# A change to a kernel

A Trainium2 kernel in raw Bass. Each change is traced through the code before it is run; then its result is given, and at the end why.

## The inputs

From the reference program:

~~~python
D_MODEL = 1024
BATCH = 1
SEQ = 128
DEPTH = 2
DEC_BATCH = 1
DEC_SEQ = 512
PAST_LEN = 128
GRID_W = 64
N_MIXERS = 2
N_RET_LAYERS = (DEPTH + 1) // 2
N_MLA_LAYERS = DEPTH // 2
RET_HEADS = 4
RET_DK = D_MODEL // RET_HEADS
RET_DV = 2 * RET_DK
RET_QK_WIDTH = RET_HEADS * RET_DK
RET_V_WIDTH = RET_HEADS * RET_DV
RET_CHUNK = 128
MLA_HEADS = 8
MLA_NOPE = 128
MLA_ROPE = 64
MLA_V = 128
MLA_Q_LORA = 384
MLA_KV_LORA = 256
ROPE_BASE = 10000.0
Q_BLOCK = 128
N_EXPERTS = 16
EC_CAPACITY_FACTOR = 2
EXPERT_FF = 1024
NORM_EPS = 1e-6
kernel_name = "hybrid_retention_mla_ec_diffusion_step"
~~~

The reference program's inputs, by name, type and shape:

~~~text
x_prompt: float32 [1, 128, 1024]
x_sample: float32 [1, 512, 1024]
state_ret_fwd: float32 [1, 1, 4, 256, 512]
state_ret_bwd: float32 [1, 1, 4, 256, 512]
cache_mla_ckv: float32 [1, 1, 128, 256]
cache_mla_krope: float32 [1, 1, 128, 64]
c: float32 [1, 1024]
c_ctx: float32 [1024]
ada_w: float32 [2, 1024, 6144]
ada_b: float32 [2, 6144]
norm_pre: float32 [2, 2, 1024]
norm_post: float32 [2, 2, 1024]
ret_w_in: float32 [1, 1024, 6144]
ret_decay_fwd: float32 [1, 4]
ret_decay_bwd: float32 [1, 4]
ret_w_out: float32 [1, 2048, 1024]
mla_w_in: float32 [1, 1024, 704]
mla_q_norm: float32 [1, 384]
mla_kv_norm: float32 [1, 256]
mla_w_q_b: float32 [1, 384, 1536]
mla_w_kv_b: float32 [1, 256, 2048]
mla_w_out: float32 [1, 1024, 1024]
moe_w_router: float32 [2, 1024, 16]
moe_w_gate: float32 [2, 16, 1024, 1024]
moe_w_up: float32 [2, 16, 1024, 1024]
moe_w_down: float32 [2, 16, 1024, 1024]
~~~

## The kernel

This version passes the check below. Parts that the changes do not touch are left out, as marked.

~~~python
from contextlib import ExitStack
import concourse.bass as bass
from concourse import mybir
F32 = mybir.dt.float32
F32R = mybir.dt.float32r
U32 = mybir.dt.uint32
ALU = mybir.AluOpType
ACT = mybir.ActivationFunctionType
AX = mybir.AxisListType.X
P = 128
D = 1024
KD = D // P
NLAT = 4
NT = 5
LAT = NLAT * P
TOK = NT * P
DEPTH = 2
ADA_CHUNKS = 12
ADA_FIRST = 4
HALF = 512
SLOT = 4096
HEADS = 4
DK, DV = 256, 512
NE = 16
PAIRS = NE // 2
# ... lines 26 to 28 left out
MH = 8
QL, KVL, ROPE = 384, 256, 64
# ... lines 31 to 36 left out
WSLOTS, HSLOTS = 8, 4
# ... lines 38 to 40 left out
RING = 5
# ... lines 42 to 44 left out
class Chain:
    def __init__(self, eng, sem):
        self.eng, self.sem, self.base, self.n = eng, sem, 0, 0
    def link(self, ins):
        self.n += 1
        ins.then_inc(self.sem, 1)
        self.eng.wait_ge(self.sem, self.base + self.n)
# ... lines 52 to 57 left out
def trunk(nc, a, o, STAGE=9):
    ctx = ExitStack()
    with ctx:
        def sb(name, shape, stack=None, dt=F32):
            return (stack or ctx).enter_context(nc.sbuf_tensor(name, shape, dt))
        def sem(name):
            return ctx.enter_context(nc.semaphore(name))
# ... lines 65 to 69 left out
        B1 = sb("B1", [P, NT, D])
        with ExitStack() as heads_memory:
            HTL = sb("HTL", [P, KD, TOK], heads_memory, F32R)
# ... lines 73 to 75 left out
        GATE = sb("GATE", [P, 2, D])
        IDENT = sb("IDENT", [P, P])
        ONES = sb("ONES", [P, P])
        ADA = sb("ADA", [P, DEPTH, 6, KD, 2])
# ... lines 80 to 85 left out
        ROWI = sb("ROWI", [P, PAIRS], dt=U32)
        SMALL = sb("SMALL", [P, 145])
        with ExitStack() as mixer_memory:
            W = sb("W", [P, 6, SLOT], mixer_memory)
# ... lines 90 to 97 stand in the diff
            HTH = sb("HTH", [P, KD, TOK], heads_memory, F32R)
            ADA_SUM1 = sb("ADA_SUM1", [P, 2, HALF], heads_memory)
# ... lines 100 to 105 stand in the diff
            ROUTE = sb("ROUTE", [P, 2, TOK], mixture_memory)
        with ExitStack() as mixture_memory:
            W_LO = sb("W_LO", [P, WSLOTS, UNIT], mixture_memory, F32R)
# ... lines 109 to 142 left out
        HT = B2[:].rearrange("p (k t) -> p k t", k=KD)
        YB2 = B2[:].rearrange("p (t d) -> p t d", t=NT)
        ps = ctx.enter_context(nc.psum_tensor("ps", [P, 8, HALF], F32))
# ... lines 146 to 207 left out
        flat = HTL[:].rearrange("p k t -> p (k t)")
# ... lines 209 to 219 left out
        take = carve(B1[:].rearrange("p t d -> p (t d)"), NLAT * D)
        XG = take(D)
        HID = take(D)
# ... lines 223 to 228 stand in the diff
        KVT = take(2, NK * P)
        take(2 * NK * P)
        KRD = take(2 * NK * P)[:, 0:NK * P].rearrange("p (t n) -> p t n", t=NK)
        RAB = take(2 * TOK)[:, 0:2 * HALF].rearrange("p (j n) -> p j n", j=2)
        RA, RB = RAB[:, 0], RAB[:, 1]
        VP = take(D)
        PR = take(2, LAT + P)
        PTP = take(P)
        KVG = take(KVL)
        CKC = take(KVL)
# ... lines 239 to 246 stand in the diff
        LATN = take(NT, WIN)
        QLT = take(3, TOK)
        take(4, TOK)
        QR = WLAST[:, 0:NT * HALF].rearrange("p (t n) -> p t n", t=NT)
        PT = WLAST[:, 0:NT * LAT].rearrange("p (t n) -> p t n", t=NT)
        OT = B2[:].rearrange("p (h t) -> p h t", h=MH)
        HT2 = [WLAST[:, 3520 + t * D:3520 + (t + 1) * D] for t in range(NLAT)] + [W[:, 2, 2304:2304 + D]]
        HT3 = REGION[:, 0:KD * TOK].rearrange("p (k t) -> p k t", k=KD)
# ... lines 255 to 268 left out
        rows_in, x_in, dec_in = sem("rows_in"), sem("x_in"), sem("dec_in")
        w_in = [sem(f"w_in{s}") for s in range(6)]
        const_ready = sem("const_ready")
        cols_tr, cols_ev = sem("cols_tr"), sem("cols_ev")
        ada_mm, ada_ev, ada_tr, ada_col = sem("ada_mm"), sem("ada_ev"), sem("ada_tr"), sem("ada_col")
        ada_ready = sem("ada_ready")
        ada2_in = [sem("ada2_in0"), sem("ada2_in1")]
        ada2_mac = sem("ada2_mac")
        x_back = sem("x_back")
# ... lines 278 to 284 stand in the diff
        slot_in = [sem(f"slot_in{s}") for s in range(WSLOTS)]
        slot_loads = [len(range(s, HEADS * HEAD_UNITS, RING)) if s < RING else 0 for s in range(WSLOTS)]
        ring_hi, ring_lo, ring_used = sem("ring_hi"), sem("ring_lo"), sem("ring_used")
        ht_hi, ht_lo, dif_ready, yt_lo = sem("ht_hi"), sem("ht_lo"), sem("dif_ready"), sem("yt_lo")
        decay_ready, dec_ready, y_rows = sem("decay_ready"), sem("dec_ready"), sem("y_rows")
        qk_mm, qk_ev, v_mm, v_ev = sem("qk_mm"), sem("qk_ev"), sem("v_mm"), sem("v_ev")
        sc_mm, sc_ev, kp_mm, kp_ev = sem("sc_mm"), sem("sc_ev"), sem("kp_mm"), sem("kp_ev")
        qx_ready, y_mm, g_mm, silg = sem("qx_ready"), sem("y_mm"), sem("g_mm"), sem("silg")
        var_ready, rsy_ready, yn_done = sem("var_ready"), sem("rsy_ready"), sem("yn_done")
        yt_mm, yt_ev, out_mm, out_acc = sem("yt_mm"), sem("yt_ev"), sem("out_mm"), sem("out_acc")
        st_mm, st_ev = sem("st_mm"), sem("st_ev")
        st_out = [sem(f"st_out{j}") for j in range(4)]
# ... lines 297 to 300 left out
        MA = {n: sem("att_" + n) for n in MLAN}
        def act_copy(out, in_, scale=1.0):
            return nc.scalar.activation(out, in_, ACT.Copy, scale=scale)
# ... lines 304 to 315 left out
        MS_ = {n: sem("mix_" + n) for n in MIXN}
        wr_in, rows_moved, xg_in = sem("wr_in"), sem("rows_moved"), sem("xg_in")
# ... lines 318 to 353 left out
        Q_BANKS, K_BANKS, V_BANKS, G_BANKS, S_BANKS = (2, 3, 6, 7), (4, 5, 0, 1), (2, 3, 6, 7, 0), (0, 1, 4, 5, 2), (1, 2, 3, 6)
        ST_BANKS = (6, 7, 4, 5)
        NORM_BANK = ((4, 6, 0, 4, 0), (4, 6, 4, 6, 4), (4, 6, 4, 6, 4), (0, 2, 0, 2, 0))
        LOGIT_BANK = (0, 6)
# ... lines 358 to 360 left out
        def _(sp):
            for e, w in enumerate(("ret_decay_fwd", "ret_decay_bwd")):
                sp.dma_start(LU[:, 4 * e:4 * e + 4], a[w].to_broadcast([P, 4])).then_inc(dec_in, 16)
# ... lines 364 to 367 left out
            sp.dma_start(W8[:, 2], ada_w[0, :, :, 0:HALF]).then_inc(w_in[2], 16)
# ... lines 369 to 372 left out
            for n in range(1, ADA_FIRST):
                sp.dma_start(W8[:, 2 + n], ada_w[0, :, :, n * HALF:(n + 1) * HALF]).then_inc(w_in[2 + n], 16)
# ... lines 375 to 388 left out
            def ring_load(h, n):
# ... lines 390 to 393 left out
                if N >= RING:
                    was, at = divmod(N - RING, HEAD_UNITS)
                    sp.wait_ge(*((out_mm, 2 * NT * (was + 1)) if at == HEAD_UNITS - 1 else (ring_used, (HEAD_UNITS - 1) * was + at + 1)))
                src, k = unit_source(h, n)
                sp.dma_start(RING_RAW[:, N % RING].rearrange("p (k n) -> p k n", k=k), src).then_inc(slot_in[N % RING], 16)
            def state_load(h):
                if h == HEADS:
                    return
# ... lines 402 to 407 stand in the diff
            sp.wait_ge(nt_xn, NT)
            for m in range(2):
                ada_load(0, m)
            for h in range(HEADS):
                for n in range(4):
                    ada_load(h, n + 2)
                    ring_load(h, n + RING)
                for n in range(4):
# ... lines 416 to 418 left out
                    ring_load(h, 4 + n + RING)
                for n in range(4):
                    ada_load(h, 12 + 3 * (n // 2) + n % 2)
# ... lines 422 to 427 stand in the diff
                ada_load(h + 1, 1)
                state_load(h + 1)
                for n in range(12, HEAD_UNITS):
                    ring_load(h, n + RING)
            sp.wait_ge(ada2_mac, 16 * NT * HEADS)
            sp.wait_ge(ada_tr, ADA_FIRST + NT * HEADS - 1)
            sp.dma_start(X[:, 0:3, :], a["x_sample"][0, 0:3 * P, :].rearrange("(t p) d -> p t d", p=P)).then_inc(x_back, 16)
            sp.wait_ge(yt_mm, NT * HEADS)
            sp.dma_start(X[:, 3, :], a["x_sample"][0, 3 * P:4 * P, :]).then_inc(x_in, 16)
            sp.dma_start(X[:, NLAT, :], a["x_prompt"][0]).then_inc(x_in, 16)
            def mix_load(layer, base, place, i, unit, fresh):
                e, w, q = unit
                if not fresh:
                    sp.wait_ge(MS_["used"], 2 * (layer * UNITS + base + i - WSLOTS + 1))
                src = a[("moe_w_gate", "moe_w_up", "moe_w_down")[w]][layer].rearrange("e (q k p) n -> e q p k n", p=P, k=2)
                if fresh and not layer and i == WSLOTS - 1:
                    sp.wait_ge(ada_tr, ADA_FIRST + NT * HEADS)
                slot = (place + i) % WSLOTS
                sp.dma_start(RAW_W[:, slot].rearrange("p (k n) -> p k n", k=2), src[bass.ds(e, 1)][0, q]).then_inc(slot_in[slot], 16)
            def store_rows(layer):
                for t in range(NLAT):
                    sp.wait_ge(nt_xn, NT * (2 * layer + 1) + t + 1)
                    sp.dma_start(xn_rows[t * P:(t + 1) * P, :], B1[:, t, :]).then_inc(rows_moved, 16)
# ... lines 451 to 457 left out
            def mix_turn(layer, p, first):
                base, place = first_unit(p, first)
                for i, unit in enumerate(turn_units(p, first)):
# ... lines 461 to 466 stand in the diff
                if layer:
                    sp.wait_ge(MS_["lg_mm"], layer)
                sp.dma_start(WR[:], a["moe_w_router"][layer].rearrange("(k p) e -> p k e", p=P)).then_inc(wr_in, 16)
                sp.wait_ge(*((MA["mo_mm"], 2 * NT) if layer else (out_mm, 2 * NT * HEADS)))
                mix_turn(layer, 0, True)
                with sp.Fori(1, PAIRS) as p:
# ... lines 473 to 478 stand in the diff
                for g in range(2):
                    sp.wait_ge(MS_["used"], 2 * (UNITS - WSLOTS + 2 * g + 2))
# ... lines 481 to 489 left out
                sp.dma_start(KVG, a["mla_kv_norm"].to_broadcast([P, KVL])).then_inc(MA["ctx_in"], 16)
                wo = a["mla_w_out"][0].rearrange("(g k p) n -> g p k n", p=P, k=4)
                wkv = a["mla_w_kv_b"][0].rearrange("(k p) (h n) -> p k h n", p=P, h=MH)
# ... lines 493 to 498 stand in the diff
                sp.wait_ge(MA["lat_ev"], NT)
                sp.dma_start(o["new_krope"][0, 0], LATN[:, NLAT, QL + KVL:WIN]).then_inc(stored, 16)
# ... lines 501 to 518 left out
        def _(pool):
# ... lines 520 to 523 left out
            nc.gpsimd.memset(ONES[:], 1.0).then_inc(const_ready, 1)
# ... lines 525 to 546 left out
            def ret_head(h, last):
                if h:
                    pool.wait_ge(sc_ev, NT * h)
                    nc.gpsimd.iota(DEC, [[1, 896]], base=-384, channel_multiplier=-1, **kw).then_inc(dif_ready, 1)
                for t in range(NT):
                    pool.wait_ge(var_ready, NT * h + t + 1)
                    chain.link(nc.gpsimd.tensor_tensor(RV[:, t:t + 1], MV[:, 2 * t + 1:2 * t + 2], EPSC, ALU.add))
                    nc.gpsimd.tensor_tensor(RSY[:, t:t + 1], RV[:, t:t + 1], NHALF[:, 0:1], ALU.pow).then_inc(rsy_ready, 1)
                    if last:
                        update_rstd(0, t - 3)
                        norm_rstd(1, t - 4)
# ... lines 558 to 638 left out
        def _(act):
# ... lines 640 to 647 left out
            act_copy(BCOL[:, 0, :], ps[:, 5, 0:48]).then_inc(cols_ev, 1)
            act_copy(BCOL[:, 1, :], ps[:, 6, 0:48]).then_inc(cols_ev, 1)
            act_copy(NCOL[:, 0:COND], ps[:, 4, 0:COND]).then_inc(cols_ev, 1)
            act_copy(NCOL[:, QN:COLS], ps[:, 4, QN:COLS]).then_inc(cols_ev, 1)
            def norm_squares(n, t, x_sem, x_needs):
                if 0 <= t < NT:
                    act.wait_ge(x_sem, x_needs)
                    nc.scalar.activation(B1[:, t, :], X[:, t, :], ACT.Square, accum_out=SSN[:, t:t + 1]).then_inc(nt_ss, 1)
            def split_hi(h, n):
# ... lines 657 to 659 left out
                act.wait_ge(slot_in[N % RING], 16 * (N // RING + 1))
                act_copy(RING_HI[:, N % RING], RING_RAW[:, N % RING]).then_inc(ring_hi, 1)
            for n in range(ADA_FIRST):
# ... lines 663 to 665 left out
                act_copy(AROW[:, n % 2, :], ps[:, n % 2, :]).then_inc(ada_ev, 1)
# ... lines 667 to 670 left out
            def norm_act_tile(n, layer, sub, t):
                act.wait_ge(nt_tr, 10 * n + 2 * t + 2)
                c = t // NLAT
                for k in range(4, 8):
                    last = nc.scalar.activation(normed(n, k, t), ps[:, NORM_BANK[n][t] + 1, (k - 4) * P:(k - 3) * P],
                                                ACT.Identity, scale=scale_col(layer, sub, k, c), bias=shift_col(layer, sub, k, c))
                last.then_inc(nt_eva, 1)
# ... lines 678 to 687 stand in the diff
                    if t:
                        act.wait_ge(ru_ss, NT * n + t)
                    nc.scalar.activation(squares, Y[:, t, :], ACT.Square, accum_out=SSU[:, t:t + 1]).then_inc(ru_ss, 1)
            split_hi(0, 1)
            act.wait_ge(ada_ready, 1)
            def tokens_hi(t):
# ... lines 694 to 696 left out
                act_copy(HTH[:, :, at], HT[:, :, at]).then_inc(ht_hi, 1)
# ... lines 698 to 709 left out
            def ret_head(h):
                last = h == HEADS - 1
                def projected(w):
                    if w and h:
                        act.wait_ge(yn_done, NT * h)
                    for m in range(2):
                        act.wait_ge(qk_mm, 4 * h + 2 * w + m + 1)
                        bank = (Q_BANKS, K_BANKS)[w][2 * m]
                        dst = (QT, KT)[w][:, m, :].rearrange("p (a n) -> p a n", a=2)
                        act_copy(dst, ps[:, bank:bank + 2, 0:QK_COLS], (1.0, DK ** -0.5)[w]).then_inc(qk_ev, 1)
# ... lines 720 to 735 left out
                nc.scalar.activation(KDEC[:, 1:2], TPOS[:, 1:2], ACT.Exp, scale=LG[:, h + 4:h + 5]).then_inc(dec_ready, 1)
# ... lines 737 to 742 stand in the diff
                split_hi(h, 10)
# ... lines 744 to 753 left out
                for t in range(1, NT + 1):
# ... lines 755 to 758 left out
                    act_copy(YT_HI[:, u % 2], ps[:, 4 + u % 2, :]).then_inc(yt_ev, 1)
# ... lines 760 to 766 left out
            def prompt_states(h):
                for j in range(4):
# ... lines 769 to 771 left out
                    act_copy(STATES[j], ps[:, ST_BANKS[j], :]).then_inc(st_ev, 1)
                    act.wait_ge(st_ev, 4 * h + j + 1)
                    dst = o[("state_fwd", "state_bwd")[j // 2]].rearrange("a b h (m p) e -> (a b h) m p e", p=P)
# ... lines 775 to 783 stand in the diff
            norm_act_tile(1, 0, 1, 0)
# ... lines 785 to 791 left out
            def latent_rows(t):
                act.wait_ge(MA["lat_mm"], t + 1)
                b = 2 * ((t + 1) % 2)
                act_copy(LATN[:, t, :], ps[:, b:b + 2, :].rearrange("p a n -> p (a n)")[:, 0:WIN]).then_inc(MA["lat_ev"], 1)
                act.wait_ge(MA["lat_ev"], t + 1)
                nc.scalar.activation(B1[:, t, 0:QL], LATN[:, t, 0:QL], ACT.Square, accum_out=LSS[:, 2 * t:2 * t + 1]).then_inc(MA["lat_ss"], 1)
                nc.scalar.activation(B1[:, t, QL:QL + KVL], LATN[:, t, QL:QL + KVL], ACT.Square, accum_out=LSS[:, 2 * t + 1:2 * t + 2]).then_inc(MA["lat_ss"], 1)
            def keys_turned(s):
                kt, bank = KV_ORDER[s], KV_BANK[s]
# ... lines 801 to 807 left out
                act_copy(KS[:, 0, kt * P:(kt + 1) * P], ps[:, bank, 2 * P:3 * P]).then_inc(MA["ks_hi"], 1)
            def mix_act(layer):
# ... lines 810 to 812 left out
                act_copy(LT[0:NE], ps[0:NE, at:at + 2, :].rearrange("p a n -> p (a n)")[:, 0:TOK]).then_inc(MS_["lt_ev"], 1)
                act.wait_ge(MS_["lgs"], b["lgs"] + 1)
                nc.scalar.activation(LGS, LGS, ACT.Exp).then_inc(MS_["ex"], 1)
                act_copy(PX_HI, B1[:, NLAT, :]).then_inc(MS_["ex"], 1)
                if not layer:
                    prompt_states(HEADS - 1)
                def split_hi(base, place, lo, hi):
                    for i in range(lo, hi):
                        slot = (place + i) % WSLOTS
                        act.wait_ge(slot_in[slot], 16 * (slot_loads[slot] + UNITS // WSLOTS * layer + (place + i) // WSLOTS + 1) + 2 * (base - place))
                        if place + i >= HSLOTS:
                            act.wait_ge(MS_["used"], b["used"] + 2 * (base + i - HSLOTS + 1))
                        act_copy(W_HI[:, (place + i) % HSLOTS], RAW_W[:, slot]).then_inc(MS_["hi"], 1)
# ... lines 826 to 833 left out
                def expert_out(e, odd, done, reused=True):
# ... lines 835 to 839 left out
                    act_copy(YE[:, odd, :].rearrange("p (a n) -> p a n", a=2), ps[0:ROWS, 4:6, :], GATES[0:ROWS, bass.ds(e, 1)]).then_inc(MS_["y_ev"], 1)
                def last_expert_out(odd, done):
                    act.wait_ge(MS_["zero"], b["zero"] + 2)
                    at, atp = 64 * odd, 64 + 32 * odd
                    if odd:
                        for half, of_half in enumerate((done - 7, done)):
                            act.wait_ge(MS_["used"], b["used"] + of_half)
                            act_copy(YE_HI[at:at + CAP, half * HALF:(half + 1) * HALF], ps[0:CAP, 4 + half, :], RG[at:at + CAP, 1, 0:1]).then_inc(MS_["y_ev"], 1)
# ... lines 848 to 852 left out
                def modulated(pair, ks=range(KD)):
                    act.wait_ge(MS_["xg_tr"], b["xg_tr"] + pair + 1)
                    act.wait_ge(MS_["xl"], b["xl"] + 2 * pair)
# ... lines 856 to 866 left out
                def split_tokens(pair, odd, done):
# ... lines 868 to 871 left out
                    act_copy(XET_HI[:, odd], XET[:, odd]).then_inc(MS_["xh"], 1)
# ... lines 873 to 875 left out
                if not layer:
                    for j in range(4):
# ... lines 878 to 883 stand in the diff
                    at = AHEAD
# ... lines 885 to 913 left out
                with act.Fori(2, PAIRS - 1) as p:
# ... lines 915 to 921 stand in the diff
                    update_squares(n, t, YB2, B1[:, t % NT, :], *((MS_["c_ev"], b["c_ev"] + t + 1) if t < NLAT else (MS_["cp_ev"], b["cp_ev"] + 1)))
# ... lines 923 to 941 left out
            def mla_act():
# ... lines 943 to 951 stand in the diff
                    for dst, lo, n in ((QS03, 0, 2), (QS45, 2, 1), (QS67, 3, 1)):
                        for r in range(2):
                            src = ps[r * ROPE:(r + 1) * ROPE, 4 + t % 2, lo * P:(lo + n) * P].rearrange("p (c t) -> p c t", c=n)
                            last = act_copy(dst[0:ROPE].rearrange("p (c r) n -> p r c n", r=2)[:, r, :, tok], src)
                    last.then_inc(MA["qs_hi"], 1)
                for t in range(NT):
                    act.wait_ge(MA["qr_mm"], t + 1)
                    act_copy(QR[:, t, :], ps[:, t % 4, :]).then_inc(MA["qr_ev"], 1)
# ... lines 960 to 963 left out
                for kt in range(NK):
                    for half in range(2):
                        act.wait_ge(MA["vv_mm"], 2 * kt + half + 1)
                        dst = B1[:, kt, half * HALF:(half + 1) * HALF] if kt < NT else VP[:, half * HALF:(half + 1) * HALF]
                        act_copy(dst, ps[:, 6 + half, :]).then_inc(MA["vv_ev"], 1)
# ... lines 969 to 980 left out
                def projected(h, n):
                    act.wait_ge(MA["kn_mm"], 2 * h + n + 1)
                    dst = (KN_HI, QN_HI)[n][:, h % 2, :]
                    act_copy(dst, ps[:, 2:4, :].rearrange("p a n -> p (a n)")[:, 0:(NK * P, TOK)[n]]).then_inc(MA["kn_hi"], 1)
                def split_out(h, t):
                    if (h, t) in WO_SPLITS:
# ... lines 987 to 990 left out
                        act_copy(WO_HI[g][:, k, :], WO_RAW[g][:, k, :]).then_inc(MA["wo_hi"], 1)
                def heads_hi(t, lo, hi):
                    act_copy(OT_HI[t][:, lo * P:hi * P].rearrange("p (h t) -> p h t", t=P), OT[:, lo:hi, t * P:(t + 1) * P]).then_inc(MA["ot_hi"], 1)
# ... lines 994 to 1047 left out
        def _(dve):
# ... lines 1049 to 1098 left out
            scale_gain(0, 0).then_inc(ada_ready, 1)
            dve.wait_ge(ada_ready, 1)
# ... lines 1101 to 1115 left out
            def ada_cols(h, t):
# ... lines 1117 to 1123 left out
                V_.tensor_tensor(cols, cols, BCOL[:, layer, at].unsqueeze(2).to_broadcast([P, 4, 2]), ALU.add).then_inc(ada_col, 1)
            def norm_dve_tile(n, layer, sub, t):
                dve.wait_ge(nt_tr, 10 * n + 2 * t + 1)
                c = t // NLAT
                for k in range(4):
                    last = V_.tensor_scalar(normed(n, k, t), ps[:, NORM_BANK[n][t], k * P:(k + 1) * P],
                                            scale_col(layer, sub, k, c), shift_col(layer, sub, k, c), ALU.mult, ALU.add)
                last.then_inc(nt_evd, 1)
# ... lines 1132 to 1150 stand in the diff
                dve.wait_ge(ht_hi, t + 1)
                at = slice(t * P, (t + 1) * P)
# ... lines 1153 to 1170 left out
            def ret_head(h):
# ... lines 1172 to 1231 left out
                for t in range(NT + 2):
# ... lines 1233 to 1249 left out
                    if t == 2 and final:
                        dve.wait_ge(ada_col, ADA_FIRST + NT * HEADS - 1)
                        scale_gain(0, 1)
                        gate_gain(0, 1).then_inc(ada_ready, 1)
# ... lines 1254 to 1270 left out
                    if t >= 2:
                        u = t - 2
                        dve.wait_ge(rsy_ready, NT * h + u + 1)
                        for half in range(2):
                            dve.wait_ge(out_mm, 2 * NT * h + 2 * u + half + 1)
                            dst, out = B1[:, u, half * HALF:(half + 1) * HALF], ps[:, 2 * (u % 2) + half, :]
                            if first:
                                V_.tensor_scalar(dst, out, RSY[:, u:u + 1], None, ALU.mult).then_inc(out_acc, 1)
                            else:
                                V_.scalar_tensor_tensor(dst, out, RSY[:, u:u + 1], dst, ALU.mult, ALU.add).then_inc(out_acc, 1)
# ... lines 1281 to 1288 stand in the diff
            norm_dve_tile(1, 0, 1, 3)
            update(0, 4, B1)
            ada_cols(HEADS - 1, 4)
            normalise(1, 4)
            norm_dve_tile(1, 0, 1, 4)
            def last_gains():
                dve.wait_ge(ada_col, ADA_FIRST + NT * HEADS)
                for sub in range(2):
                    scale_gain(1, sub)
                    gate_gain(1, sub).then_inc(ada_ready, 1)
# ... lines 1299 to 1326 left out
            def mix_dve(layer):
# ... lines 1328 to 1419 left out
                def accumulate(t, bank):
                    dve.wait_ge(MS_["c_mm"], b["c_mm"] + t + 1)
                    V_.tensor_tensor(YB2[:, t, :], ps[:, bank:bank + 2, :].rearrange("p a n -> p (a n)"), YB2[:, t, :], ALU.add).then_inc(MS_["c_ev"], 1)
                def accumulate_prompt(bank):
                    dve.wait_ge(MS_["cp_mm"], b["cp_mm"] + 1)
                    V_.tensor_tensor(YB2[:, NLAT, :], ps[:, bank:bank + 2, :].rearrange("p a n -> p (a n)"), YB2[:, NLAT, :], ALU.add).then_inc(MS_["cp_ev"], 1)
                def first_rows_modulated():
                    dve.wait_ge(MS_["xg_tr"], b["xg_tr"] + 1)
                    dve.wait_ge(MS_["xl"], b["xl"])
# ... lines 1429 to 1463 left out
                with dve.Fori(1, PAIRS - 1) as p:
# ... lines 1465 to 1471 stand in the diff
                def last_rows(t):
# ... lines 1473 to 1479 left out
                for t in range(NT):
# ... lines 1481 to 1494 left out
                    if not layer and t == 3:
# ... lines 1496 to 1502 stand in the diff
                keys_rest(2)
                latents_scaled(3)
# ... lines 1505 to 1511 stand in the diff
                V_.tensor_tensor(CKO, LATN[:, NLAT, QL:QL + KVL], KVG, ALU.mult).then_inc(MA["cko"], 1)
# ... lines 1513 to 1523 left out
                for t in range(NLAT):
# ... lines 1525 to 1528 left out
                    rotate(v(QR[:, t, :]), CS[:, 0, t, :].unsqueeze(1).to_broadcast([P, MH, ROPE]),
                           CS[:, 1, t, :].unsqueeze(1).to_broadcast([P, MH, ROPE]), v(RA), v(RB), None).then_inc(MA["qr_rot"], 1)
# ... lines 1531 to 1612 left out
        def _(pe):
            T = nc.tensor
            def mm(out, lhsT, rhs, first, last):
                return T.matmul(out, lhsT, rhs, start=first, stop=last)
            def tr(out, in_, n=P):
                return T.transpose(out, in_, IDENT[0:n, 0:n])
# ... lines 1619 to 1623 left out
            tr(ps[:, 4, 0:COLS], RAW[0:COLS, 0, :], COLS).then_inc(cols_tr, 1)
            tr(ps[:, 5, 0:48], RAW[0:48, 1, :], 48).then_inc(cols_tr, 1)
            tr(ps[:, 6, 0:48], RAW[0:48, 2, :], 48).then_inc(cols_tr, 1)
# ... lines 1627 to 1648 left out
            for n in range(ADA_FIRST):
# ... lines 1650 to 1659 left out
                    last = mm(ps[at, n % 2, :], COND32[:, k, :], W8[:, 2 + n, k, :], k < 4, k >= 4)
                last.then_inc(ada_mm, 1)
# ... lines 1662 to 1671 stand in the diff
            norm_pe_tile(0, 3)
            keep_busy(2, 1)
# ... lines 1674 to 1691 left out
            def ret_head(h):
# ... lines 1693 to 1712 left out
                for w in range(0 if h else 1, 2):
                    for k in range(KD):
                        if k % 4 == 0:
                            unit = ring_unit(2 * w + k // 4)
                        for m in range(2):
                            at = slice(k % 4 * DK + m * P, k % 4 * DK + (m + 1) * P)
                            for half in range(2):
                                to = slice(half * QK_COLS, (half + 1) * QK_COLS)
                                out = ps[:, (Q_BANKS, K_BANKS)[w][2 * m + half], 0:QK_COLS]
                                if k == 0 and h:
                                    if w == 0:
                                        pe.wait_ge(*((st_ev, 4 * h - 2) if m else (out_acc, 2 * NT * h - 2)))
                                    else:
                                        pe.wait_ge(*((out_acc, 2 * NT * h) if m else (st_ev, 4 * h)))
# ... lines 1727 to 1736 left out
                for k in range(KD):
                    if k % 2 == 0:
                        unit = ring_unit(4 + k // 2)
# ... lines 1740 to 1745 stand in the diff
                            pe.wait_ge(qk_ev, 4 * h + 2)
                        if k == 0 and t in (2, 3) and h:
# ... lines 1748 to 1751 left out
                        last = three(ps[:, V_BANKS[t], :], (HTH[:, k, tok], HTL[:, k, tok]), (unit[0][:, at], unit[1][:, at]), k == 0, k == KD - 1,
                                     k % 2 == 0 and t == 0)
                        if k == KD - 1:
                            last.then_inc(v_mm, 1)
                for t in range(NLAT):
                    if t:
                        pe.wait_ge(v_ev, NT * h + t)
                    for m in range(2):
# ... lines 1760 to 1764 left out
                for m in range(2):
                    last = mm(ps[:, 7, 0:P], KT[:, m, LAT:TOK], QT[:, m, LAT:TOK], m == 0, m == 1)
                last.then_inc(sc_mm, 1)
                for m in range(2):
                    last = tr(ps[:, 7, (m + 1) * P:(m + 2) * P], KT[:, m, LAT:TOK])
                last.then_inc(kp_mm, 1)
                for k in range(KD):
                    if k % 2 == 0:
                        unit = ring_unit(8 + k // 2)
                    if k == 6:
                        pe.wait_ge(sc_ev, NT * h + 4)
# ... lines 1776 to 1781 stand in the diff
                        last = three(ps[:, G_BANKS[t], :], (HTH[:, k, tok], HTL[:, k, tok]), (unit[0][:, at], unit[1][:, at]), k == 0, k == KD - 1,
# ... lines 1783 to 1785 left out
                def out(u):
# ... lines 1787 to 1790 left out
                    if u >= 2:
                        pe.wait_ge(out_acc, 2 * NT * h + 2 * (u - 1))
                    for c in range(4):
# ... lines 1794 to 1796 left out
                        for half in range(2):
                            to = slice(half * HALF, (half + 1) * HALF)
                            bank = ps[:, 2 * (u % 2) + half, :]
# ... lines 1800 to 1810 left out
                for t in range(NT + 2):
# ... lines 1812 to 1839 left out
                    if t >= 2:
# ... lines 1841 to 1843 left out
                        elif t == NT + 1:
                            pe.wait_ge(yt_lo, NT * HEADS)
                            norm_pe_tile(1, 0)
                            pe.wait_ge(yn_done, NT * HEADS)
                            norm_pe_tile(1, 1)
                        out(t - 2)
                if h < HEADS - 1:
# ... lines 1851 to 1862 stand in the diff
            pe.wait_ge(out_acc, 2 * NT * HEADS)
            def mix_pe(layer):
                b = {n: layer * v for n, v in per_layer.items()}
                n, bank, tokens = 2 * layer + 1, LOGIT_BANK[layer], (HT, HT3)[layer]
# ... lines 1867 to 1889 left out
                if not layer:
                    pe.wait_ge(ada_col, ADA_FIRST + NT * HEADS)
# ... lines 1892 to 1906 left out
                def prompt_rows(ks):
                    for k in ks:
                        bank = 4 + k // 2 if k < 4 else k // 2 - 2
# ... lines 1910 to 1961 left out
                def combine_prompt(bank, emptied):
# ... lines 1963 to 1966 left out
                    for half in range(2):
                        last = mm(ps[:, bank + half, :], CTP[:], YEP[:, half * HALF:(half + 1) * HALF], True, True)
# ... lines 1969 to 1971 left out
                pe.wait_ge(st_ev, 4 * HEADS)
                prompt_rows(range(0, 4))
                prompt_rows(range(4, KD))
# ... lines 1975 to 1980 stand in the diff
                    if not first:
                        pe.wait_ge(MS_["h"], b["h"] + 2 * p)
                    pe.wait_ge(MS_["xl"], b["xl"] + 2 * p + 1)
# ... lines 1984 to 1998 left out
                    pe.wait_ge(MS_["xl"], b["xl"] + 2 * p + 2)
# ... lines 2000 to 2006 left out
                        up(base, place, down_b, 1, 4, 16)
# ... lines 2008 to 2013 stand in the diff
                turn(0, True, False)
                with pe.Fori(1, PAIRS - 1) as p:
                    turn(p, False, False)
                turn(PAIRS - 1, False, True)
                base, place = first_unit(PAIRS, False)
                pe.wait_ge(MS_["t_lo"], b["t_lo"] + 2 * NE)
# ... lines 2020 to 2030 stand in the diff
            def mla_pe():
                base = [16 * n for n in BEFORE_MLA]
                def latents(t, n):
                    lo, hi = ((0, HALF), (HALF, WIN))[n]
# ... lines 2035 to 2042 left out
                def keys_turned(s):
                    kt, bank = KV_ORDER[s], KV_BANK[s]
# ... lines 2045 to 2047 left out
                    tr(ps[:, bank, 2 * P:3 * P], KRD[:, kt, :]).then_inc(MA["kv_tr"], 1)
                def turned(queries, keys):
                    pe.wait_ge(MA["ql_ev"], queries)
                    pe.wait_ge(MA["ks_hi"], keys)
                    pe.wait_ge(MA["ks_lo"], keys)
# ... lines 2053 to 2056 left out
                for t in range(NT):
# ... lines 2058 to 2065 left out
                    if t + 1 < NT:
                        if t == 3:
                            turned(2, 2)
                        norm_pe_tile(2, t + 1)
# ... lines 2070 to 2078 stand in the diff
                        queries_turned(1)
                        keys_turned(1)
                    if t == 3:
# ... lines 2082 to 2089 stand in the diff
                    pe.wait_ge(*((MA["qr_rot"], t + 1) if t < NLAT else (MA["qr_ev"], NT)))
                    if t >= 2:
                        pe.wait_ge(MA["qrt_ev"], t - 1)
                    for c in range(4):
                        last = tr(ps[:, 4 + t % 2, c * P:(c + 1) * P], QR[:, t, c * P:(c + 1) * P])
                    last.then_inc(MA["qrt_tr"], 1)
                for t in range(NT):
# ... lines 2097 to 2112 left out
                    if t == 3:
                        turned(NT, NK)
# ... lines 2115 to 2121 stand in the diff
                            pe.wait_ge(MA["vv_ev"], 2 * kt + half - 1)
                        for c in range(2):
# ... lines 2124 to 2160 left out
                def head_out(h, part):
                    if not part:
                        pe.wait_ge(MA["pt_ev"], NT * (h + 1) - 1)
                    bank = (4 if h == MH - 1 else 2) + part
# ... lines 2165 to 2277 left out
    for name, shape in _OUTS:
# ... lines 2279 to 2282 left out
~~~

## The check

Each version is built for the chip and then run in the instruction-level simulator with its race detector on. The run must end, and the outputs must be finite and agree with the reference within bounds. A version can fail by a data race, a semaphore race, a deadlock, NaN or inf, wrong values, a read of memory that it has not written, or a refusal by the build. The simulator fills memory that was never written with NaN and refuses most reads of bytes that still belong to an earlier tile.

## Change 1, to the kernel above

~~~diff
--- before.py
+++ after.py
@@ -90,8 +90,6 @@
             REGION = sb("REGION", [P, 8960], mixer_memory)
         with ExitStack() as heads_memory:
             RING_RAW = sb("RING_RAW", [P, RING, D], heads_memory)
-            sb("BEFORE_ROWS4", [P, RING * D + KD * TOK + 2 * HALF], heads_memory)
-            ROWS4 = sb("ROWS4", [P, 2, HALF], heads_memory)
         with ExitStack() as heads_memory:
             RING_LO = sb("RING_LO", [P, RING, D], heads_memory, F32R)
             RING_HI = sb("RING_HI", [P, RING, D], heads_memory, F32R)
@@ -100,6 +98,7 @@
             YT_HI = sb("YT_HI", [P, 2, HALF], heads_memory, F32R)
             YT_LO = sb("YT_LO", [P, 2, HALF], heads_memory, F32R)
             HEADS_F32 = sb("HEADS_F32", [P, 14336], heads_memory)
+            GROW0 = sb("GROW0", [P, 2, P], heads_memory)
         with ExitStack() as mixture_memory:
             RAW_W = sb("RAW_W", [P, WSLOTS, UNIT], mixture_memory)
             sb("BEFORE_ROUTE", [P, 12672], mixture_memory)
@@ -223,6 +222,9 @@
         XETP = take(KD, NE, CAPP)
         xn_rows = nc.dram_tensor("xn_rows", [LAT, D], F32).ap()
         mix_rows = nc.dram_tensor("mix_rows", [TOK, D], F32).ap()
+        gate_rows = nc.dram_tensor("gate_rows", [2, 4, D], F32).ap()
+        GROW13 = B1[:, NLAT, 0:2 * P].rearrange("p (c n) -> p c n", c=2)
+        GATE_COLS = ADA[:].rearrange("p l (s j) k c -> p (l s) j k c", j=3)[:, :, 2]
         YE = B2[0:ROWS, 2 * D:4 * D].rearrange("p (o d) -> p o d", o=2)
         ROWO = IDX[:, CAP:ROWS]
         take = carve(REGION, 8960)
@@ -239,8 +241,6 @@
         LSS, LMS, LRS = take(2 * NT), take(2 * NT), take(2 * NT)
         RMX, RNM, RSM, RRC = take(2), take(2), take(2), take(2)
         CKO = PR[:, 0, 0:KVL]
-        GATE_BANK = (6, 7, 6, 7)
-        DIAG = PR.rearrange("p a n -> p (a n)")[:, KVL:KVL + 2 * HALF].rearrange("p (j n) -> p j n", j=2)
         QL_BANK = (4, 4, 6, 4, 4)
         KV_ORDER, KV_BANK = (1, 2, 3, 0, 4, 5), (5, 5, 7, 7, 5, 5)
         take = carve(WLAST, 2 * SLOT)
@@ -278,7 +278,7 @@
         dve_chain, pool_chain = sem("dve_chain"), sem("pool_chain")
         nt_ss, nt_rstd, nt_xn, nt_tr = sem("nt_ss"), sem("nt_rstd"), sem("nt_xn"), sem("nt_tr")
         nt_evd, nt_eva = sem("nt_evd"), sem("nt_eva")
-        gate_diag, gate_mm, gate_ev = sem("gate_diag"), sem("gate_mm"), sem("gate_ev")
+        gate_tr, gate_ev, gate_saved, gate_in = sem("gate_tr"), sem("gate_ev"), sem("gate_saved"), sem("gate_in")
         ru_ss, ru_rstd, x_ready = sem("ru_ss"), sem("ru_rstd"), sem("x_ready")
         stored = sem("stored")
         s0_in = sem("s0_in")
@@ -402,6 +402,10 @@
                 sp.wait_ge(ada_mm, 4) if h == 0 else sp.wait_ge(y_mm, NT * h)
                 for e, st in enumerate(("state_ret_fwd", "state_ret_bwd")):
                     sp.dma_start(S0[:, e], a[st].rearrange("a b h (m p) e -> (a b h) p m e", p=P)[h]).then_inc(s0_in, 16)
+            def gates_save(rows, first, gates):
+                sp.dma_start(gate_rows[:, first:first + gates].rearrange("c g (k p) -> (g k) c p", p=P), rows).then_inc(gate_saved, 16)
+            def gates_load(n):
+                sp.dma_start(GATE[:], gate_rows[:, n, :].unsqueeze(0).to_broadcast([P, 2, D])).then_inc(gate_in, 16)
             for n in range(RING):
                 ring_load(0, n)
             state_load(0)
@@ -422,6 +426,12 @@
                     if n % 2:
                         ada_load(h, 14 + 3 * (n // 2))
                     ring_load(h, 8 + n + RING)
+                if h == 1:
+                    sp.wait_ge(gate_ev, 1)
+                    gates_save(GROW0[0:KD], 0, 1)
+                if h == 2:
+                    sp.wait_ge(gate_saved, 16)
+                    gates_load(0)
                 ada_load(h, 18)
                 ada_load(h, 19)
                 ada_load(h + 1, 0)
@@ -461,6 +471,9 @@
                     if first and i == WSLOTS:
                         store_rows(layer)
                     mix_load(layer, base, place, i, unit, first and i < WSLOTS)
+                    if first and not layer and i == WSLOTS + 1:
+                        sp.wait_ge(gate_ev, 2)
+                        gates_save(GROW13[0:3 * KD], 1, 3)
                 if first:
                     clear_rows(layer)
             def mix_all(layer):
@@ -473,6 +486,9 @@
                     mix_turn(layer, p, False)
                 for q in range(4):
                     mix_load(layer, 24 * PAIRS - 4, 20, q, (NE - 1, 2, q), False)
+                sp.wait_ge(gate_saved, 32)
+                sp.wait_ge(MS_["xl"], 2 * PAIRS * (layer + 1))
+                gates_load(2 * layer + 1)
                 sum_back(layer)
             def mla_loads():
                 wi = a["mla_w_in"][0].rearrange("(g k p) n -> g p k n", p=P, k=4)
@@ -493,6 +509,7 @@
                 sp.wait_ge(x_ready, 2 * NT)
                 for c in range(2):
                     sp.dma_start(WV_[:, c], wkv[:, c, :, P:2 * P]).then_inc(w_in[4], 16)
+                gates_load(2)
                 sp.wait_ge(MA["lat_mm"], NT)
                 for c in range(2):
                     sp.dma_start(WK_[:, c], wkv[:, c, :, 0:P]).then_inc(w_in[0], 16)
@@ -678,10 +695,9 @@
             def norm_act(n, layer, sub):
                 for t in range(NT):
                     norm_act_tile(n, layer, sub, t)
-            def gates_act(n, quarters=range(4), banks=range(4)):
-                for j in quarters:
-                    act.wait_ge(gate_mm, 4 * n + j + 1)
-                    act_copy(GATE[:, j // 2, (j % 2) * HALF:(j % 2 + 1) * HALF], ps[:, banks[j], :]).then_inc(gate_ev, 1)
+            def gates_act(n, rows, bank):
+                act.wait_ge(gate_tr, n)
+                act_copy(rows, ps[0:rows.shape[0], bank, 0:2 * P].rearrange("p (c n) -> p c n", c=2)).then_inc(gate_ev, 1)
             def update_squares(n, t, Y, squares, ready, needs):
                 if 0 <= t < NT:
                     act.wait_ge(ready, needs)
@@ -737,6 +753,8 @@
                 split_hi(h, 7)
                 split_hi(h, 8)
                 split_hi(h, 9)
+                if h == 1:
+                    gates_act(1, GROW0[0:KD], 1)
                 for t in range(NT):
                     act.wait_ge(v_mm, NT * h + t + 1)
                     act_copy(V[:, t, :], ps[:, V_BANKS[t], :]).then_inc(v_ev, 1)
@@ -775,9 +793,7 @@
                     act.dma_start(dst[h, j % 2], STATES[j]).then_inc(st_out[j], 16)
             def ret_squares(t):
                 update_squares(0, t, B1, CROSS.rearrange("p a n -> p (a n)"), out_acc, 2 * NT * (HEADS - 1) + 2 * (t + 1))
-            ret_head(0)
-            gates_act(0)
-            for h in range(1, HEADS):
+            for h in range(HEADS):
                 ret_head(h)
             ret_squares(3)
             norm_squares(1, 2, x_ready, 3)
@@ -878,6 +894,8 @@
                         act.wait_ge(st_out[j], 16 * HEADS)
                 split_tokens(0, 0, None)
                 split_tokens(0, 1, None)
+                if not layer:
+                    gates_act(2, GROW13[0:3 * KD], 4)
                 def turn(p, first, last, odd_reused=True):
                     base, place = first_unit(p, first)
                     up_a, down_b, up_b, down_a = turn_parts(first)
@@ -915,7 +933,6 @@
                     turn(p, False, False)
                 turn(PAIRS - 1, False, True)
                 split_hi(*first_unit(PAIRS, False), AHEAD, DOWN)
-                gates_act(2 * layer + 1)
                 last_expert_out(1, 2 * UNITS)
                 n = 2 * layer + 1
                 def squares(t):
@@ -943,9 +960,7 @@
                 latent_rows(NT - 2)
                 keys_turned(3)
                 keys_turned(4)
-                gates_act(2, (0, 1), GATE_BANK)
                 latent_rows(NT - 1)
-                gates_act(2, (2, 3), GATE_BANK)
                 def rotary_hi(t):
                     act.wait_ge(MA["qrt_tr"], t + 1)
                     tok = slice(t * P, (t + 1) * P)
@@ -1132,19 +1147,11 @@
             def norm_dve(n, layer, sub):
                 for t in range(NT):
                     norm_dve_tile(n, layer, sub, t)
-            def gates_dve(n, layer, sub, diag, quarters=range(4)):
-                for j in quarters:
-                    if j >= 2:
-                        dve.wait_ge(gate_mm, 4 * n + j - 1)
-                    for q in range(4):
-                        k = 4 * (j % 2) + q
-                        last = V_.tensor_scalar(diag[:, j % 2, q * P:(q + 1) * P], IDENT[:], ADA[:, layer, 3 * sub + 2, k, j // 2:j // 2 + 1], None, ALU.mult)
-                    last.then_inc(gate_diag, 1)
             def update(n, t, Y):
                 if 0 <= t < NT:
                     dve.wait_ge(ru_rstd, NT * n + t + 1)
                     if t == 0:
-                        dve.wait_ge(gate_ev, 4 * (n + 1))
+                        dve.wait_ge(gate_in, 16 * (n + 1))
                     chain.link(V_.scalar_tensor_tensor(Y[:, t, :], Y[:, t, :], RSTDU[:, t:t + 1], GATE[:, t // NLAT, :], ALU.mult, ALU.mult))
                     V_.tensor_tensor(X[:, t, :], X[:, t, :], Y[:, t, :], ALU.add).then_inc(x_ready, 1)
             def tokens_lo(t):
@@ -1281,8 +1288,6 @@
             ret_head(0)
             dve.wait_ge(ada_col, ADA_FIRST + 2)
             gate_gain(0, 0).then_inc(ada_ready, 1)
-            dve.wait_ge(ada_ready, 2)
-            gates_dve(0, 0, 0, ROWS4)
             for h in range(1, HEADS):
                 ret_head(h)
             norm_dve_tile(1, 0, 1, 2)
@@ -1465,7 +1470,6 @@
                     turn(p, False, False)
                 turn(PAIRS - 1, False, True)
                 split_lo(*first_unit(PAIRS, False), AHEAD, DOWN)
-                gates_dve(n, layer, 1, HID.rearrange("p (j n) -> p j n", j=2))
                 odd_expert_out_lo(0)
                 odd_expert_out_lo(1)
                 dve.wait_ge(rows_moved, SUMMED * (layer + 1))
@@ -1496,7 +1500,6 @@
                         queries_turned(0)
                         keys_rest(0)
                         latents_scaled(1)
-                        gates_dve(2, 1, 0, DIAG, (0, 1))
                 dve.wait_ge(x_ready, NT * (n + 1))
             def mla_dve():
                 queries_turned(2)
@@ -1505,7 +1508,6 @@
                 keys_rest(3)
                 queries_turned(3)
                 keys_rest(4)
-                gates_dve(2, 1, 0, DIAG, (2, 3))
                 latents_scaled(4)
                 dve.wait_ge(MA["lat_n"], NT)
                 dve.wait_ge(MA["ctx_in"], 16 * 5)
@@ -1662,10 +1664,10 @@
                 if 1 <= n < ADA_FIRST - 1:
                     ada_columns(n - 1)
             ada_columns(ADA_FIRST - 1)
-            def gates_pe(n, diag, quarters=range(4), banks=range(4)):
-                for j in quarters:
-                    pe.wait_ge(gate_diag, 4 * n + j + 1)
-                    mm(ps[:, banks[j], :], ONES[:], diag[:, j % 2, :], True, True).then_inc(gate_mm, 1)
+            def gates_turned(first, gates, bank):
+                for c in range(2):
+                    last = tr(ps[0:gates * KD, bank, c * P:(c + 1) * P], GATE_COLS[:, first:first + gates, :, c])
+                last.then_inc(gate_tr, 1)
             norm_pe_tile(0, 2)
             pe.wait_ge(ada_col, ADA_FIRST)
             keep_busy(2, 2)
@@ -1740,6 +1742,9 @@
                     if k in (2, 6):
                         pe.wait_ge(*((qk_ev, 4 * h + 4) if k == 2 else (ada_col, ADA_FIRST + NT * h + 1)))
                         ada_columns2(h, k // 4)
+                    if k == 4 and h == 1:
+                        pe.wait_ge(ada_ready, 2)
+                        gates_turned(0, 1, 1)
                     at = slice(k % 2 * HALF, (k % 2 + 1) * HALF)
                     for t in range(NT):
                         if k == 0 and t == 0:
@@ -1776,6 +1781,8 @@
                         ada_columns2(h, 2)
                     at = slice(k % 2 * HALF, (k % 2 + 1) * HALF)
                     for t in range(NT):
+                        if k == 0 and t == 1 and h == 1:
+                            pe.wait_ge(gate_ev, 1)
                         if k == 0:
                             pe.wait_ge(*((v_ev, NT * h + 5), (sc_ev, NT * h + 1), (ada_col, ADA_FIRST + NT * h + 2), (ada_col, ADA_FIRST + NT * h + 2), (sc_ev, NT * h + 2))[t])
                         tok = slice(t * P, (t + 1) * P)
@@ -1851,12 +1858,7 @@
                     pe.wait_ge(yt_lo, NT * (h + 1))
                     prompt_state(2)
                     prompt_state(3)
-            ret_head(0)
-            pe.wait_ge(st_ev, 4)
-            pe.wait_ge(out_acc, 2 * NT)
-            gates_pe(0, ROWS4)
-            pe.wait_ge(gate_ev, 4)
-            for h in range(1, HEADS):
+            for h in range(HEADS):
                 ret_head(h)
             norm_pe_tile(1, 2)
             norm_pe_tile(1, 3)
@@ -1975,6 +1977,9 @@
                 gather(0)
                 keep_busy(3, 4)
                 pe.wait_ge(MS_["xp_ev"], b["xp_ev"] + 2)
+                if not layer:
+                    pe.wait_ge(ada_ready, 5)
+                    gates_turned(1, 3, 4)
                 def turn(p, first, last):
                     base, place = first_unit(p, first)
                     up_a, down_b, up_b, down_a = turn_parts(first)
@@ -2008,6 +2013,8 @@
                     pe.wait_ge(MS_["t_lo"], b["t_lo"] + 4 * p + 2)
                     if not first:
                         pe.wait_ge(MS_["y_ev"], b["y_ev"] + 2 * p)
+                    if first and not layer:
+                        pe.wait_ge(gate_ev, 2)
                     down(base, place, up_b, 0, 4)
                     hidden_tr(2 * p + 1)
                     down(base, place, up_b, 4, 2 * DOWN)
@@ -2020,11 +2027,8 @@
                 pe.wait_ge(MS_["y_lo"], b["y_lo"] + 1)
                 for i in range(KD):
                     down_half(base, place, 0, i)
-                    if i % 2:
-                        gates_pe(2 * layer + 1, HID.rearrange("p (j n) -> p j n", j=2), (i // 2,))
                 for i in range(KD):
                     down_half(base, place, 1, i)
-                pe.wait_ge(gate_ev, 4 * (2 * layer + 2))
                 for t in range(NLAT):
                     combine(t, LAST_BANK[t], 0 if t < 3 else 1)
                 combine_prompt(LAST_BANK[NLAT], 2)
@@ -2070,9 +2074,6 @@
                     if t >= 2:
                         queries_turned((0, 2, 3)[t - 2])
                         keys_turned((0, 2, 4)[t - 2])
-                    if t == 4:
-                        turned(3, 4)
-                        gates_pe(2, DIAG, (0, 1), GATE_BANK)
                     latents(t, 1).then_inc(MA["lat_mm"], 1)
                     if t == 2:
                         turned(1, 1)
@@ -2082,8 +2083,6 @@
                         turned(3, 3)
                         pe.wait_ge(MA["ctx_in"], 16 * 5)
                         keys_turned(3)
-                pe.wait_ge(gate_ev, 10)
-                gates_pe(2, DIAG, (2, 3), GATE_BANK)
                 for s in (2, 3):
                     pe.wait_ge(w_in[s], base[s] + 16)
                 def rotary_tr(t):
@@ -2115,7 +2114,6 @@
                     if t >= 2:
                         rotary_tr(t - 2)
                 pe.wait_ge(w_in[4], base[4] + 32)
-                pe.wait_ge(gate_ev, 12)
                 for kt in range(NK):
                     for half in range(2):
                         if kt >= 1:
~~~

### Trace

1. The hunks in order.
 - SBUF: BEFORE_ROWS4 and ROWS4 go; GROW0 [P,2,128] is added to the heads stack after HEADS_F32.
 - Names: DRAM gate_rows [2,4,1024]; GROW13 on B1[:, 4, 0:256]; GATE_COLS on ADA; GATE_BANK and DIAG go.
 - Semaphores: gate_diag and gate_mm go; gate_tr, gate_saved and gate_in come; gate_ev stays, now with two counts.
 - SP: gates_save at h==1 and in the first mixture turn; gates_load 0 at h==2, 1 and 3 in mix_all, 2 in mla_loads.
 - ACT: gates_act copies transposed rows, at h==1 after split_hi(h, 9) and after split_tokens(0, 1, None) in layer 0; the old calls go.
 - DVE: gates_dve goes; update waits on gate_in.
 - PE: gates_turned into bank 1 (V loop, h==1, k==4) and bank 4 (layer 0, before the turns); waits on gate_ev in the G loop and in the first turn; the old gates_pe and their gate_ev waits go.

2. Shapes. ADA is [P,2,6,8,2], with element strides 96, 16, 2, 1. Splitting 6 into s,j gives s stride 48, and l stride 96 = 2*48, so (l s) merges. `[:, :, 2]` leaves [P,4,8,2]. For gates=3 the transpose input is [P,3,8] at fixed c, with output 24 rows by 128 columns. The output starts at partition 0 in fp32, and two c blocks fill 256 columns of one bank. The gates_save pattern has g stride 1024 = 8*128, so (g k) merges to 24 rows, matching GROW13[0:24]. The operands are legal for PE, ACT and DMA: only ACT reads the PSUM, and the DMAs touch SBUF and DRAM.

3. Does the gate index agree with its consumer? The flat index is 2*layer+sub. update n=0,1,2,3 needs gates 0,1,2,3, and SP loads 0, 1 (mix_all(0)), 2 (mla_loads), 3 (mix_all(1)). gate_in reaches 16, 32, 48, 64, and `dve.wait_ge(gate_in, 16 * (n + 1))` asks for the same values. Each row holds D as (k p), so column k, partition p lands at k*128+p. Index c is kept, as GATE[:, c] was before.

4. Are the GATE overwrites ordered? Load 1 follows `MS_["xl"]` at 16, which depends on mixture token work printed after update 0 on DVE. Load 2 follows `sp.wait_ge(x_ready, 2 * NT)`, and each x_ready increment follows the chained read of GATE. Load 3 follows xl at 32, after update 2. DRAM reads follow gate_saved 16 for gate 0 and 32 for gates 1 to 3. The two saves are separated by the wait at 16, so their increments do not mix.

5. ada_ready counts: 1 scale_gain(0,0); 2 gate_gain(0,0); 3 gate_gain(0,1); 4 and 5 in last_gains. The PE wait of 2 in head 1 covers gate 0, and 5 covers gates 1 to 3. Both agree.

6. Can head 1 deadlock? PE at V k==4 waits ada_ready 2, given by DVE after ret_head(0). ACT passes split_hi 7, 8, 9 first; slot reuse at distance 5 needs units 2, 3, 4 used, and unit 4 is used at V k=0,1, before k==4. ACT then waits gate_tr 1, which PE gives without needing any V copy. SP reaches its gate_ev wait only after ring_load(1, 16), which needs unit 11 used, later than PE's own gate_ev wait. No cycle appears.

7. Bank 1 around the head 1 transpose. K_BANKS = (4,5,0,1), so bank 1 holds K, m=1, half 1. At V k==2 PE waits `qk_ev, 4 * h + 4` = 8, so K is out before `gates_turned(0, 1, 1)` at k==4. V_BANKS = (2,3,6,7,0) avoid bank 1. The banks of ada_columns2 are left out. The transpose itself starts on an emptied bank as far as the printed lines show.

8. Who next writes bank 1? S_BANKS = (1,2,3,6), with the score loop between V and G:
 `for t in range(NLAT): if t: pe.wait_ge(v_ev, NT * h + t)`, then `for m in range(2):`.
 The guards match reuse: t=1 is bank 2, freed by v_ev 6 (V tile 0); t=2 is bank 3, freed by v_ev 7; t=3 is bank 6, freed by v_ev 8. t=0 is bank 1 and has no wait. The matmul lines are left out, but G confirms the use: G_BANKS[1] = 1 waits `sc_ev, NT * h + 1`, the first score's evacuation. So score 0 writes bank 1 before G t=1.

9. Is ACT's read of bank 1 ordered before score 0? The new `pe.wait_ge(gate_ev, 1)` stands in the G loop at k==0, t==1, after all scores. The waits between PE's k==4 and score 0 have to supply the order otherwise.
 - ring_unit(6) and ring_unit(7) need splits that ACT issues before gates_act (it has split 7, 8 and 9 by then).
 - At k==6, `ada_col, ADA_FIRST + NT * h + 1` comes from DVE's ada_cols; no printed line makes it depend on gate_ev or on anything ACT does after gates_act.
 - The qk_ev waits concern earlier ACT work.
 - v_ev, which ACT raises after gates_act, is first awaited at t=1 of the scores, already past score 0.
 So ACT may sit on split_hi(1, 9), waiting for its load, while PE finishes V and starts score 0. ACT's read ps[0:8, 1, 0:256] and PE's write of bank 1 share the quadrant. The Trainium skill's PSUM page says any two engines on one bank and quadrant must be separated, with no arbitration by the hardware. Besides a collision, the gate rows could be replaced by scores. The G wait comes too late to protect the copy; this is an unordered pair.

10. Mixture: bank 4 is written after `xp_ev` +2, when the prompt rows in banks 4 and 5 have been evacuated. The next visible use is the down product into 4:6, guarded by `gate_ev, 2` before `down(base, place, up_b, 0, 4)`. ACT issues gates_act(2) before turn(0), and PE gives gate_tr before its own turn, so no cycle.

11. GROW13 overlays B1 tile 4. ACT read it for PX_HI, which PE's prompt rows use, and PE's prompt-row work is over by xp_ev. The later squares into B1 tile 4 follow the sum-back transfers, which SP issues after `gate_saved, 32`. The other mixture carve covers only tiles 0 to 3. GROW0 is saved at h==1 with gate_saved awaited at h==2, long before mixture memory is reused.

12. Weighing. Shapes, indices, DRAM ordering, GATE reuse and bank 4 hold. The remaining fault is bank 1 in head 1: the ACT copy of gate 0 against PE's first score matmul, with the only direct wait placed after the scores. The omitted score lines could hold another wait, but the printed `if t:` guard excludes t=0. Wrong values would need a bad interleaving, whereas the missing order holds on every schedule, so a race report is expected first.

Verdict before the run: it fails with a data race (chance of passing: 12 in 100).

### Result

The version was refused by the build.

~~~text
AssertionError: matmul: the stationary operand (lhsT) lowers to [[192, 128], [48, 3], [2, 8]], which must be a [K, M] pattern with exactly one free dimension (got 3 dims including the partition dim); slice or rearrange lhsT so its free dims merge (the compiler back end: "RHS AP can only have one free dimension")
  line 2244, in _: mix_pe(0)
  line 1982, in mix_pe: gates_turned(1, 3, 4)
  line 1669, in gates_turned: last = tr(ps[0:gates * KD, bank, c * P:(c + 1) * P], GATE_COLS[:, first:first + gates, :, c])
  line 1620, in tr: return T.transpose(out, in_, IDENT[0:n, 0:n])
~~~

## Trying a fix

The message shows [48, 3], [2, 8] for the stationary operand: three gates 48 elements apart, eight columns two apart. Since 8 * 2 = 16, not 48, they cannot merge, contrary to step 2. The change's three-gate `GATE_COLS` slice causes this; the one-gate slice has one free dim. A repair needs one constant step. Columns 40 to 95 of a merged (l j k) axis have step 2 and put seven vectors on 56 PSUM rows. Saving them as DRAM rows 3 to 9 leaves gate n at row 3n, with one DMA and unchanged semaphore counts; separate transposes would need aligned output partitions and more copies. Step 9's bank 1 fault is mended too: the `gate_ev` wait moves before score 0.

~~~diff
--- before.py
+++ after.py
@@ -223,7 +223,7 @@
         xn_rows = nc.dram_tensor("xn_rows", [LAT, D], F32).ap()
         mix_rows = nc.dram_tensor("mix_rows", [TOK, D], F32).ap()
-        gate_rows = nc.dram_tensor("gate_rows", [2, 4, D], F32).ap()
+        gate_rows = nc.dram_tensor("gate_rows", [2, 10, D], F32).ap()
         GROW13 = B1[:, NLAT, 0:2 * P].rearrange("p (c n) -> p c n", c=2)
-        GATE_COLS = ADA[:].rearrange("p l (s j) k c -> p (l s) j k c", j=3)[:, :, 2]
+        GATE_COLS = ADA[:].rearrange("p l j k c -> p (l j k) c")
         YE = B2[0:ROWS, 2 * D:4 * D].rearrange("p (o d) -> p o d", o=2)
         ROWO = IDX[:, CAP:ROWS]
@@ -406,5 +406,5 @@
                 sp.dma_start(gate_rows[:, first:first + gates].rearrange("c g (k p) -> (g k) c p", p=P), rows).then_inc(gate_saved, 16)
             def gates_load(n):
-                sp.dma_start(GATE[:], gate_rows[:, n, :].unsqueeze(0).to_broadcast([P, 2, D])).then_inc(gate_in, 16)
+                sp.dma_start(GATE[:], gate_rows[:, 3 * n, :].unsqueeze(0).to_broadcast([P, 2, D])).then_inc(gate_in, 16)
             for n in range(RING):
                 ring_load(0, n)
@@ -474,5 +474,5 @@
                     if first and not layer and i == WSLOTS + 1:
                         sp.wait_ge(gate_ev, 2)
-                        gates_save(GROW13[0:3 * KD], 1, 3)
+                        gates_save(GROW13[0:7 * KD], 3, 7)
                 if first:
                     clear_rows(layer)
@@ -896,5 +896,5 @@
                 split_tokens(0, 1, None)
                 if not layer:
-                    gates_act(2, GROW13[0:3 * KD], 4)
+                    gates_act(2, GROW13[0:7 * KD], 4)
                 def turn(p, first, last, odd_reused=True):
                     base, place = first_unit(p, first)
@@ -1667,5 +1667,5 @@
             def gates_turned(first, gates, bank):
                 for c in range(2):
-                    last = tr(ps[0:gates * KD, bank, c * P:(c + 1) * P], GATE_COLS[:, first:first + gates, :, c])
+                    last = tr(ps[0:gates * KD, bank, c * P:(c + 1) * P], GATE_COLS[:, (first + 2) * KD:(first + 2 + gates) * KD, c])
                 last.then_inc(gate_tr, 1)
             norm_pe_tile(0, 2)
@@ -1762,4 +1762,6 @@
                     if t:
                         pe.wait_ge(v_ev, NT * h + t)
+                    elif h == 1:
+                        pe.wait_ge(gate_ev, 1)
                     for m in range(2):
                         last = mm(ps[:, S_BANKS[t], :], KT[:, m, t * P:(t + 1) * P], QT[:, m, 0:LAT], m == 0, m == 1)
@@ -1782,6 +1784,4 @@
                     at = slice(k % 2 * HALF, (k % 2 + 1) * HALF)
                     for t in range(NT):
-                        if k == 0 and t == 1 and h == 1:
-                            pe.wait_ge(gate_ev, 1)
                         if k == 0:
                             pe.wait_ge(*((v_ev, NT * h + 5), (sc_ev, NT * h + 1), (ada_col, ADA_FIRST + NT * h + 2), (ada_col, ADA_FIRST + NT * h + 2), (sc_ev, NT * h + 2))[t])
@@ -1980,5 +1980,5 @@
                 if not layer:
                     pe.wait_ge(ada_ready, 5)
-                    gates_turned(1, 3, 4)
+                    gates_turned(3, 7, 4)
                 def turn(p, first, last):
                     base, place = first_unit(p, first)
~~~

The transpose input becomes [2, 56], one free dim, and all intervening columns should be ready by `ada_ready` 5. Loads use DRAM rows 0, 3, 6 and 9; rows 1 and 2 stay unread. The earlier bank 1 wait needs ring units 8 and 9, whose slots are released before the scores, so no cycle appears. The main risks are left-out uses of bank 4 or B1 tile 4, and another refusal of a DMA or pattern hidden by the first one. Chance of passing: 70 in 100.

The patched version passed the check.

The run confirms that [2, 56] builds and that all outputs agree; the patched version was not run on a chip. The patch cures the refusal, but transposes and saves four unused vectors. The bank 1 wait had no run of its own. "separate transposes would need aligned output partitions and more copies" is false: six column blocks at partition 0, over two banks, need one copy.

## Why change 1 failed

Without `perf_mode=DoubleRow`, a stationary operand may have one free dimension beside its partitions, once the free dims that can merge have merged; the build's message states the rule for this transpose. A slice over several gates keeps it only if the gate step equals the k count times the k step. In ADA the vectors between two gates prevent that, while one gate alone, or an unbroken range of vectors at fixed c, keeps it. Before the change `gates_pe` passed `ONES[:]` as the stationary operand, which has one free dimension.

On a chip. The build refuses this version, so no program exists and nothing reaches a chip.

The trace in hindsight. Step 2 went wrong. It checked the merge of l and s and the output side, noted the input as [P,3,8], and then declared "The operands are legal for PE, ACT and DMA" without asking whether 3 and 8 merge. The strides it had listed answer that. Step 12 repeats the error where it says that the shapes hold and calls bank 1 the remaining fault.

Step 9 forecast a race on bank 1 between `act_copy(rows, ps[0:rows.shape[0], bank, ...])` and the first score matmul. The build stopped before any simulation, so no run tested this. The patched version moves `pe.wait_ge(gate_ev, 1)` from the G loop to before score 0, which fits the suspicion but does not prove it. Step 12 expected a race report first, although a refusal by the build precedes any run.

To carry over. When a change feeds a multi-dimensional slice to a matmul or transpose as the stationary operand, write its lowered [step, count] pairs and check that the free dimensions whose count is above 1 merge into one: the outer step must equal inner count times inner step.
